# A change to a kernel

A Trainium2 kernel in raw Bass. Each change is traced through the code before it is run; then its result is given, and at the end why.

## The inputs

From the reference program:

~~~python
D_MODEL = 1024
BATCH = 1
SEQ = 256
DEPTH = 2
CHUNK = 64
N_MIXERS = 4
N_A = len(range(0, DEPTH, N_MIXERS))
N_B = len(range(1, DEPTH, N_MIXERS))
N_C = len(range(2, DEPTH, N_MIXERS))
N_D = len(range(3, DEPTH, N_MIXERS))
EPS = 1e-6
Q_BLOCK = 128
MLA_HEADS = 16
MLA_NOPE = 64
MLA_ROPE = 32
MLA_QK = MLA_NOPE + MLA_ROPE
MLA_V = 64
MLA_Q_RANK = 384
MLA_KV_RANK = 256
ROPE_BASE = 10000.0
ML_HEADS = 4
ML_QK = D_MODEL // 8
ML_V = D_MODEL // 4
GATE_CAP = 15.0
GLA_HEADS = 4
GLA_K = D_MODEL // 8
GLA_V = D_MODEL // 4
GLA_GATE_RANK = 16
GLA_TAU = 16.0
CONV_WIDTH = 31
D_FF = 4 * D_MODEL
N_A_LAYERS = DEPTH // 2
N_B_LAYERS = DEPTH - N_A_LAYERS
D_FF_2 = 2816
CONV_WIDTH_2 = 3
N_HEADS = 16
N_KV_GROUPS = 4
HEADS_PER_GROUP = N_HEADS // N_KV_GROUPS
HEAD_DIM = D_MODEL // N_HEADS
N_BRANCH = 3
CMP_BLOCK = 32
CMP_STRIDE = 16
CMP_HIDDEN = 2 * HEAD_DIM
SLC_BLOCK = 64
N_SELECT = 16
WINDOW = 512
N_BUCKETS = 32
MAX_EXACT = N_BUCKETS // 2
MAX_DISTANCE = 4096
NEG = -1e30
def setup_inputs(seed=0):
    out = dict(first_inputs(seed))
    for name, value in second_inputs(seed + 1).items():
        if name != "x":
            out[name + "_2"] = value
    return out
def setup_inputs(seed=0):
    import zlib
    import numpy as np
    out = dict(_drawn_inputs(seed))
    spreads = {}
    factors = {'norm_mix': 2.83,
     'mla_q_norm': 8.0,
     'mla_kv_norm': 8.0,
     'mla_q_gain': 8.0,
     'mla_k_gain': 8.0,
     'mlstm_head_norm': 6.938,
     'ffn1_norm_2': 8.0,
     'mix_norm_2': 3.63,
     'ffn2_norm_2': 21.486,
     'attn_q_norm_2': 27.336,
     'kv_norm_2': 26.603,
     'k_norm_2': 23.448,
     'cmp_pe_k_2': 106.845,
     'cmp_pe_v_2': 199.555,
     'rel_bias_2': 29.062}
    for name, (base, spread) in spreads.items():
        noise = np.random.default_rng([zlib.crc32(name.encode()), seed]).standard_normal(out[name].shape)
        drawn = base * np.exp(spread * noise) if base else spread * noise
        out[name] = __import__('jax').numpy.asarray(drawn.astype(out[name].dtype))
    for name, factor in factors.items():
        out[name] = (out[name] * factor).astype(out[name].dtype)
    return out
~~~

## The kernel

This version passes the check below. Parts that the changes do not touch are left out, as marked.

~~~python
from contextlib import ExitStack
import numpy as np
import concourse.bass as bass
from concourse import mybir
F32 = mybir.dt.float32
F32R = mybir.dt.float32r
ACT = mybir.ActivationFunctionType
ALU = mybir.AluOpType
AX_X = mybir.AxisListType.X
P = 128
S = 256
TB = S // P
# ... lines 13 to 21 left out
H, NOPE, ROPE, VD = 16, 64, 32, 64
QK = NOPE + ROPE
HALF = ROPE // 2
KQ, KKV = Q_RANK // P, KV_RANK // P
# ... lines 26 to 31 left out
G, HG, DH = 4, 4, 64
NC, CSTRIDE, CBLOCK = 15, 16, 32
# ... lines 34 to 66 left out
def constants():
# ... lines 68 to 71 left out
    put("blockdiag", np.kron(np.eye(2), np.ones((DH, DH))))
    put("causal", np.triu(np.ones((P, P))))
    put("select", np.kron(np.eye(MH), np.ones((1, P))))
# ... lines 75 to 82 left out
    hot[bucket, np.arange(2 * S)] = rel >= 0
    hot[BUCKETS] = np.where(rel < 0, NEG, 0.0)
    put("onehot", hot)
    freq = np.float32(10000.0) ** (-np.arange(HALF, dtype=np.float32) / np.float32(HALF))
    ang = (np.arange(S, dtype=np.float32)[:, None] * freq[None, :]).astype(np.float32)
    for name, f in (("cos", np.concatenate([np.cos(ang)] * 2, axis=1)), ("sin", np.concatenate([-np.sin(ang), np.sin(ang)], axis=1))):
        put(name, f.reshape(TB, P, ROPE).transpose(1, 0, 2).reshape(P, TB * ROPE))
    put("valid", (np.arange(S) >= CBLOCK - 1).astype(np.float32).reshape(TB, P).T)
    put("groups", np.kron(np.eye(G), np.ones((NC, 1))))
    at = CONST["onehot"]
    for tb in range(TB):
        c[QK + tb, at + tb * P:at + tb * P + 64] = 1.0
        c[QK + tb, at + S + tb * P + 64:at + S + (tb + 1) * P] = NEG
    return c
def build(nc, x_in, tiles, vecs, rows, consts, rel_bias, w1c_k, w1c_v, w2c_k, w2c_v, y_out):
    ctx = ExitStack()
    with ctx:
        def sb(name, shape, dt=F32):
            return ctx.enter_context(nc.sbuf_tensor(name, shape, dt))
        def sem(name):
            return ctx.enter_context(nc.semaphore(name))
        raw = [sb(f"raw{s}", [P, TILE]) for s in range(RING)]
        w_hi = [sb(f"w_hi{s}", [P, TILE], F32R) for s in range(RING)]
        w_lo = [sb(f"w_lo{s}", [P, TILE], F32R) for s in range(RING)]
        x = sb("x", [P, KD * S])
        scratch = sb("scratch", [P, 12 * S])
        half, fsum, sq = ([scratch[:, (4 * j + s) * S:(4 * j + s + 1) * S] for s in range(4)] for j in range(3))
        sil = [sb(f"sil{s}", [P, S]) for s in range(2)]
        vec = sb("vec", [P, N_VEC])
        row = sb("row", [P, N_ROW])
        con = sb("con", [P, N_CONST])
        ones = sb("ones", [P, P])
        eps = sb("eps", [P, 1])
        std = sb("std", [P, 64])
        rstd = sb("rstd", [P, 64])
        ssq = sb("ssq", [P, S])
        stdb = sb("stdb", [P, S])
        rb = sb("rb", [P, S])
        rs = sb("rs", [P, S])
        relb = sb("relb", [BUCKETS + 1, H])
        bias_row = sb("bias_row", [H, 2 * S])
        kT = sb("kT", [P, 4 * S])
        vtok = sb("vtok", [P, TB * 2 * G * (DH + 1) + P - DH - 1])
        kcT = sb("kcT", [P, G * NC])
        vc = sb("vc", [P, G * DH])
        sb("apart", [P, 120])
        with nc.sbuf_tensor("os", [P, KD * 2 * S], F32R) as os_:
            pass
        bias = sb("bias", [P, H * S])
        with nc.sbuf_tensor("w1c_all", [P, 2 * 16 * P], F32) as w1c_all:
            pass
        xs = sb("xs", [P, KD * 2 * S], F32R)
        sb("apart_h", [P, 128])
        with nc.sbuf_tensor("hs", [P, FF1 * 2 * S], F32R) as hs:
            pass
        arena = sb("arena", [P, FF1 * 2 * S])
        def part(at, n):
            return arena[:, at:at + n]
        psum = ctx.enter_context(nc.psum_tensor("psum", [P, 8 * BANK], F32))
        def bank(b, a=0, z=BANK, p=slice(None)):
            return psum[p, b * BANK + a:b * BANK + z]
        def const(name, a, z, p=slice(None)):
            at = CONST[name]
            return con[p, at + a:at + z]
        ident = const("ident", 0, P)
        STAT, RB = 4, 5
        tile_loaded = [sem(f"tile_loaded{s}") for s in range(RING)]
        hi_ready, lo_ready = sem("hi_ready"), sem("lo_ready")
        tile_done = sem("tile_done")
        out_read = sem("out_read")
        half_ready = sem("half_ready")
        vec_loaded, loaded = sem("vec_loaded"), sem("loaded")
        x_loaded = [sem(f"x_loaded{j}") for j in range(4)]
        n_gates = sem("n_gates")
        const_ready = sem("const_ready")
        ssq_ready = sem("ssq_ready")
        stat_done, std_ready = sem("stat_done"), sem("std_ready")
        sq_ready = sem("sq_ready")
        xhi_ready, xs_ready = sem("xhi_ready"), sem("xs_ready")
        hhi_ready, hs_ready = sem("hhi_ready"), sem("hs_ready")
# ... lines 163 to 168 stand in the diff
        head_sq, head_sum, head_std = sem("head_sq"), sem("head_sum"), sem("head_std")
        head_k, a_mask, a_rows, a_rope = sem("head_k"), sem("a_mask"), sem("a_rows"), sem("a_rope")
        cq_added = sem("cq_added")
        a_keys, pool_step = sem("a_keys"), sem("pool_step")
        a_st, a_turn, a_qkT, a_s, a_max, a_exp = (sem(f"a_{n}") for n in ("st", "turn", "qkT", "s", "max", "exp"))
        a_pT, a_pTs, a_pv, a_o = (sem(f"a_{n}") for n in ("pT", "pTs", "pv", "o"))
        o_turn = {n: sem(f"turn_{n}") for n in ("o_a", "o_m", "o_n")}
        m_gates, m_tanh, m_rows, m_at, m_cols, m_floor, m_bcd, m_st, m_logw, m_exp, m_ptd = (
            sem(f"m_{n}") for n in ("gates", "tanh", "rows", "at", "cols", "floor", "bcd", "st", "logw", "exp", "ptd"))
        m_one_, m_num, m_hd, m_sqd, m_stdd, m_gated = (sem(f"m_{n}") for n in ("one", "num", "hd", "sqd", "stdd", "gated"))
        c_loaded, c_loaded2, c_sqd, c_sum, c_std, c_bias, c_gelu, c_kc, c_kcsqd, c_kcss, c_kcstdd = (
            sem(f"c_{n}") for n in ("loaded", "loaded2", "sqd", "sum", "std", "bias", "gelu", "kc", "kcsqd", "kcss", "kcstdd"))
        c_flat_, c_swap, c_swapped = (sem(f"c_{n}") for n in ("flat", "swap", "swapped"))
        c_kn, c_kt, c_kT, c_hd, c_vcd, c_end = (sem(f"c_{n}") for n in ("kn", "kt", "kT", "hd", "vcd", "end"))
        n_gturn, n_sqd, n_sum, n_std_, n_root, n_scaled, n_turn, n_qTd, n_cs, n_clog, n_cexp, n_cTs, n_co = (
            sem(f"n_{n}") for n in ("gturn", "sqd", "sum", "std", "root", "scaled", "turn", "qTd", "cs", "clog", "cexp", "cTs", "co"))
        n_s, n_log, n_exp, n_pT, n_pTd, n_pv, n_od, n_added, n_oo = (
            sem(f"n_{n}") for n in ("s", "log", "exp", "pT", "pTd", "pv", "od", "added", "oo"))
        half0, hid0, sil0, n_half, n_hid, n_sil = {}, {}, {}, 0, 0, 0
        SCALED = ["down_0", "down_1", "out_0", "out_1", "out_2", "out_3"]
        for name, _, outs in STAGES:
            half0[name], hid0[name], sil0[name] = n_half, n_hid, n_sil
            kind = name.split("_")[0]
            if kind == "up":
                n_half += outs
            n_hid += {"up": outs, "glu": outs // 2, "cin": outs // 3}.get(kind, 0)
            n_sil += {"glu": outs // 2}.get(kind, 0)
        RES = [n for n, _, _ in STAGES if n.split("_")[0] in ("wo", "down", "out", "cout")]
        POOL_TILES = [(TILE0["uq"] + 2, TILE0["wo_a"] + RING), (TILE0["mv"] + RING, TILE0["wo_m"] + RING), (TILE0["nq"] + RING, TILE0["wo_n"] + RING)]
        DVE_TILES = [(0, POOL_TILES[0][0]), (POOL_TILES[0][1], POOL_TILES[1][0]), (POOL_TILES[1][1], POOL_TILES[2][0]), (POOL_TILES[2][1], N_TILES)]
        class Steps:
            def __init__(self):
                self.base, self.n = 0, 0
            def mark(self, ins):
                ins.then_inc(dve_step, 1)
                self.n += 1
                return self.base + self.n
        def at(t, start, n):
            return t[:, start:start + n] if isinstance(start, int) else t[:, bass.ds(start, n)]
        cqf = part(0, (KQ + KKV) * S)
        q_tok = part(2048, TB * H * QK)
        k_tok = part(2048 + 3072, TB * H * NOPE)
        v_tok = part(2048 + 5120, TB * H * (VD + 1))
        v3 = v_tok.rearrange("p (n c) -> p n c", c=VD + 1)
        o_tok = part(0, TB * H * VD)
        kr_tok = part(9248, TB * ROPE)
        ss = part(9312, 4 * H + 2)
        rope_t = [part(9408 + P * j, P) for j in range(2)]
        mscr = [part(9664 + 1024 * j, 1024) for j in range(3)]
        HEAD_SQ = [(k_tok[:, tb * 1024:(tb + 1) * 1024], NOPE, 2 * H + tb * H) for tb in range(TB)] + [(kr_tok, ROPE, 4 * H)]
        HEAD_SQ += [(q_tok[:, tb * 1536 + j * 768:tb * 1536 + (j + 1) * 768], QK, tb * H + j * 8) for j in range(2) for tb in range(TB)]
        prob = [part(9664 + 384 * j, 384) for j in range(2)]
        probT = [part(9664 + 768 + 384 * j, 384) for j in range(2)]
        q_st = [part(12736 + 768 * j, TB * 2 * QK) for j in range(2)]
        k_st = [part(12736 + 768 * j + 384, TB * 2 * QK) for j in range(2)]
        qkT = [part(14272 + 512 * j, 512) for j in range(2)]
        mx, nmx, rinv = ([part(15296 + 8 * j + 2 * u, TB) for u in range(4)] for j in range(3))
        turn_bank, score_bank = ([(OUT0["uv"] + j + k) % 4 for k in range(2)] for j in (0, 2))
        gq, gk = row[:, ROW["q_gain"]:ROW["q_gain"] + QK], row[:, ROW["k_gain"]:ROW["k_gain"] + QK]
        kr3 = kr_tok.rearrange("p (t h d) -> p t h d", t=TB, h=1)
        cos, sin = (con[:, CONST[n]:CONST[n] + TB * ROPE].rearrange("p (t d) -> p t d", t=TB) for n in ("cos", "sin"))
        def rotate(engine, then, v, heads):
            a, b = (t[:, 0:TB * heads * ROPE].rearrange("p (t h d) -> p t h d", t=TB, h=heads) for t in rope_t)
            c4, s4 = (t.unsqueeze(2).to_broadcast([P, TB, heads, ROPE]) for t in (cos, sin))
            engine.tensor_tensor(a, v, c4, ALU.mult)
            engine.tensor_tensor(b[:, :, :, 0:HALF], v[:, :, :, HALF:], s4[:, :, :, 0:HALF], ALU.mult)
            then(engine.tensor_tensor(b[:, :, :, HALF:], v[:, :, :, 0:HALF], s4[:, :, :, HALF:], ALU.mult))
            return engine.tensor_tensor(v, a, b, ALU.add)
        ASQ = part(2048, KD * S)
        def ahead(step, i, u, n):
            if not (isinstance(i, int) and 4 * i + u + n >= H):
                step(i + 1 if u + n >= 4 else i, (u + n) % 4)
        def heads_loop(engine, *steps_):
            def four(i):
                for u in range(4):
                    for step in steps_:
                        step(i, u)
            four(0)
            with engine.Fori(1, H // 4 - 1) as i:
                four(i)
# ... lines 249 to 333 left out
        def _(sp):
# ... lines 335 to 358 left out
        def _(pool):
            pool.memset(ones[:, :], 1.0).then_inc(const_ready, 1)
# ... lines 361 to 367 left out
            def stage(h, first):
                def cols(t, size):
# ... lines 370 to 374 left out
                then.n = first
                qs, ks = (t[h // 2 % 2].rearrange("p (t h d) -> p t h d", t=TB, h=2) for t in (q_st, k_st))
                rk = cols(rstd[:, 2 * H:4 * H], 1)
                gains = gq.unsqueeze(1).unsqueeze(1).to_broadcast([P, TB, 2, QK])
                pool.tensor_tensor(ks[:, :, :, 0:NOPE], cols(k_tok, NOPE), rk.to_broadcast([P, TB, 2, NOPE]), ALU.mult)
                pool.tensor_tensor(ks[:, :, :, NOPE:QK], kr3.to_broadcast([P, TB, 2, ROPE]), rk.to_broadcast([P, TB, 2, ROPE]), ALU.mult)
                then(pool.tensor_tensor(qs, cols(q_tok, QK), gains, ALU.mult))
                rotate(pool, then, qs[:, :, :, NOPE:QK], 2).then_inc(a_st, 1)
            pool.wait_ge(loaded, 16 * 3)
            for j in range(2):
                pool.tensor_copy(qkT[j][QK:QK + TB, :], const("onehot", 0, 2 * S, slice(QK, QK + TB))).then_inc(a_rows, 1)
# ... lines 386 to 423 left out
        def _(act):
# ... lines 425 to 442 left out
            def used(name, tiles_, first=0):
                for t in range(TILE0[name] + first, TILE0[name] + tiles_):
# ... lines 445 to 478 left out
            def up(name):
                t0, o0 = TILE0[name], OUT0[name]
                with act.Fori(0, FF1 // 4) as i:
                    for u in range(4):
# ... lines 483 to 488 left out
                        act.activation(at(hs, i * (8 * S) + u * 2 * S, S), fsum[b][:, :], ACT.Copy).then_inc(hhi_ready, 1)
            def glu(name, between=None):
                t0, o0 = TILE0[name], OUT0[name]
                between = between or {}
                def four(i):
                    for u in range(4):
# ... lines 495 to 498 left out
                        else:
                            act.activation(at(hs, i * (4 * S) + (u // 2) * 2 * S, S), fsum[(o0 + u) % 4][:, :],
# ... lines 501 to 509 left out
            def conv():
                name = "cin"
                t0, o0 = TILE0[name], OUT0[name]
                with act.Fori(0, KD // 4) as i:
                    for u in range(12):
                        split(t0 + u + RING, i * 3)
                        if u % 3 == 2:
                            m = u // 3
                            act.wait_ge(out_read, i * 12 + (o0 + u + 1))
                            act.activation(at(hs, i * (8 * S) + m * 2 * S, S), conv_y[m % 2], ACT.Copy).then_inc(hhi_ready, 1)
            def mla():
# ... lines 521 to 558 left out
                def turned(i, u):
                    act.wait_ge(a_turn, i * 4 + (u + 1))
                    act.activation(qkT[u % 2][0:QK, :], bank(turn_bank[u % 2], 0, 512, slice(0, QK)), ACT.Copy).then_inc(a_qkT, 1)
# ... lines 562 to 589 left out
            def mlstm():
# ... lines 591 to 599 left out
                act.activation(m_tf, m_nb, ACT.Ln, bias=ones[0:MH, 0:1]).then_inc(m_tanh, 1)
# ... lines 601 to 652 left out
            def other_rows(o):
                act.wait_ge(c_swap, o + 1)
                blk, g = c_blk[o // 2], 2 * (o % 2)
                act.activation(blk[0:DH, :, g + 1], by_step(bank(6 + o % 2, 0, S, slice(0, DH)), 0), ACT.Copy)
                act.activation(blk[DH:P, :, g], by_step(bank(6 + o % 2, 0, S, slice(DH, P)), 1), ACT.Copy).then_inc(c_swapped, 1)
# ... lines 658 to 811 left out
        def _(dve):
# ... lines 813 to 817 left out
            def take_lo(t, q=0):
# ... lines 819 to 821 left out
                if isinstance(q, int) and t + RING * q in (first for first, _ in DVE_TILES if first):
# ... lines 823 to 847 left out
            def plain(name, outs, dst, p=slice(None), lo=False, between=None):
# ... lines 849 to 856 left out
            def narrow(name, width, out_bank=None):
                b = OUT0[name] % 4
                dve.wait_ge(tile_done, TILE0[name] + 1)
                dve.tensor_copy(fsum[b][0:width, :], bank(out_bank or b, 0, S, slice(0, width))).then_inc(out_read, 1)
# ... lines 861 to 922 left out
            def h_lo(name, src, chunk, count):
                dve.wait_ge(hhi_ready, count)
                dve.tensor_tensor(at(hs, chunk + S, S), src, hi_of(at(hs, chunk, S)), ALU.subtract).then_inc(hs_ready, 1)
# ... lines 926 to 998 left out
            def mla():
# ... lines 1000 to 1008 left out
                first, second = (ASQ[:, 0:2 * KQ * S].rearrange("p (k s) -> p k s", s=KQ * S)[:, :, n * S:(n + 1) * S] for n in range(2))
                then(dve.tensor_tensor(first, first, second, ALU.add))
# ... lines 1011 to 1015 left out
                def head_sums(n):
                    src, d, first = HEAD_SQ[n]
                    w = src.shape[-1]
                    dve.wait_ge(head_sq, n + 1)
                    dve.tensor_reduce(ss[:, first:first + w // d], mscr[n % 3][:, 0:w].rearrange("p (n d) -> p n d", d=d), AX_X, ALU.add)\
# ... lines 1021 to 1043 left out
                dve.tensor_scalar(bias_row[:, :], bank(6, 0, 2 * S, slice(0, H)), -1.0, None, ALU.mult).then_inc(bias_done, 1)
# ... lines 1045 to 1079 left out
                def outputs(i, u):
# ... lines 1081 to 1083 left out
                    first = i * (4 * VD) + u * VD
                    o = o3[:, :, first:first + VD] if isinstance(i, int) else o3[:, :, bass.ds(first, VD)]
# ... lines 1086 to 1101 left out
            def mlstm():
# ... lines 1103 to 1105 left out
                for o, (dst, b) in enumerate(((m_ti, "b_i"), (m_tf, "b_f"))):
                    k = OUT0["mgate"] + o
                    dve.wait_ge(tile_done, TILE0["mgate"] + o + 1)
                    dve.tensor_tensor(dst, bank(k % 4, 0, S, slice(0, MH)), rb[0:MH, :], ALU.mult).then_inc(out_read, 1)
# ... lines 1110 to 1187 left out
            def nsa_kv():
# ... lines 1189 to 1206 left out
                for o in range(4):
# ... lines 1208 to 1212 left out
                    for e, own in enumerate((g, g + 1)):
                        rows = slice(e * DH, (e + 1) * DH)
# ... lines 1215 to 1237 left out
            def compressed():
# ... lines 1239 to 1244 left out
                for e in range(2):
                    rows = slice(e * DH, (e + 1) * DH)
# ... lines 1247 to 1252 left out
                dve.tensor_tensor(vc[0:n, :].rearrange("p (g d) -> p g d", g=G),
                                  bank(7, 0, DH, slice(0, n)).unsqueeze(1).to_broadcast([n, G, DH]),
                                  const("groups", 0, G, slice(0, n)).unsqueeze(2).to_broadcast([n, G, DH]), ALU.mult).then_inc(c_end, 1)
            def nsa():
# ... lines 1257 to 1281 left out
                def compressed_logits(g):
                    views = [(cl3[tb][:, 8 * g:8 * g + 8, 0:c], c, first) for tb, (c, first) in enumerate(((NC0, 9), (NC, 1)))]
                    for tb, (cl, c, first) in enumerate(views):
                        raw_ = bank(n_bank[tb], SIDE, BANK).rearrange("p (j x) -> p j x", j=4)[:, :, 0:2 * NC]
                        ins = dve.tensor_tensor(cl.rearrange("p (j e) c -> p j e c", e=2),
                                                raw_.rearrange("p j (e c) -> p j e c", e=2)[:, :, :, 0:c],
                                                b4[:, 8 * g:8 * g + 8, first:first + c, CSTRIDE - 1].rearrange("p (j e) c -> p j e c", e=2),
                                                ALU.add)
                    then(ins)
                    for tb, (cl, c, _) in enumerate(views):
                        ins = dve.tensor_reduce(cmx3[:, tb, 8 * g:8 * g + 8], cl, AX_X, ALU.min)
                    then(ins)
                    for tb, (cl, c, _) in enumerate(views):
# ... lines 1295 to 1299 left out
                def compressed_scales(g):
                    dve.wait_ge(n_cexp, 2 * g + 2)
                    mine = slice(8 * g, 8 * g + 8)
                    for tb, c in enumerate((NC0, NC)):
                        ins = dve.tensor_reduce(crs3[:, tb, mine], cl3[tb][:, mine, 0:c], AX_X, ALU.add)
                    then(ins)
                    then(dve.reciprocal(crs3[:, :, mine], crs3[:, :, mine]))
                    then(dve.tensor_tensor(csc3[:, :, mine], crs3[:, :, mine], gate4[:, :, mine, 0], ALU.mult))
                    valid = const("valid", 0, TB).unsqueeze(2).to_broadcast([P, TB, 8])
                    then(dve.tensor_tensor(csc3[:, :, mine], csc3[:, :, mine], valid, ALU.mult))
                def compressed_outputs(g, tb):
                    if g:
                        dve.wait_ge(n_oo, 4)
                    src = psum[:, 0:4 * BANK].rearrange("p (b c) -> p b c", b=4)[:, :, SIDE:].rearrange("p b (e d) -> p b e d", e=2)
                    dve.tensor_tensor(n_oc[:, tb * 512:(tb + 1) * 512].rearrange("p (b e d) -> p b e d", b=4, e=2), src,
                                      csc3[:, tb, 8 * g:8 * g + 8].rearrange("p (b e) -> p b e", b=4).unsqueeze(3).to_broadcast([P, 4, 2, DH]),
                                      ALU.mult).then_inc(n_co, 1)
                def logits(k, e):
                    h = 2 * k + e
                    dve.wait_ge(n_s, h + 1)
                    if k >= 2:
                        dve.wait_ge(n_exp, h - 3)
                    for tb, (a, z) in enumerate([(0, P), (P, 3 * P)]):
                        table = bias[:, h * S + (P if tb == 0 else 0):(h + 1) * S]
                        for br in range(2):
                            m = 2 * tb + br
                            ins = dve.tensor_tensor_reduce(out=n_l[h % 4][:, br * 384 + a:br * 384 + z], in0=bank(n_bank[2 * e + br], a, z), in1=table,
                                                           scale=1.0, scalar=3.0e38, op0=ALU.add, op1=ALU.min,
                                                           accum_out=n_mn[h % 4][:, m:m + 1])
                    ins.then_inc(n_log, 1)
                def outputs(k, e):
                    h = 2 * k + e
                    dve.wait_ge(n_pv, h + 1)
                    pv = bank(6 + e).rearrange("p (n c) -> p n c", c=P)
                    ri, sc = n_ri[h % 4], n_sc[h % 4]
                    then(dve.reciprocal(ri.unsqueeze(2), pv[:, :, DH:DH + 1]))
                    then(dve.tensor_tensor(sc.rearrange("p (t b) -> p t b", b=2), ri.rearrange("p (t b) -> p t b", b=2),
                                           gate4[:, :, h, 1:3], ALU.mult))
                    if h >= 4:
                        dve.wait_ge(n_added, h - 3)
                    dve.tensor_tensor(n_br[h % 4].rearrange("p (n d) -> p n d", d=DH), pv[:, :, 0:DH],
                                      sc.unsqueeze(2).to_broadcast([P, 4, DH]), ALU.mult).then_inc(n_od, 1)
                dve.tensor_scalar(n_nr, rstd[:, 0:TB], -1.0, None, ALU.mult).then_inc(n_root, 1)
                then(dve.tensor_scalar(n_nr8, rstd[:, 0:TB], -DH ** -0.5, None, ALU.mult))
                dve.memset(n_cl[0], 0.0)
                dve.memset(n_cpT, 0.0)
                evacuate(0)
                query_sums(0)
                query_scales(0)
                dve.wait_ge(bias_in, 16 * (P // COPIES))
                evacuate(1)
                logits(0, 0)
                query_sums(1)
                narrow("ngate", 3 * H, 6)
                dve.wait_ge(n_cs, TB)
                compressed_logits(0)
                logits(0, 1)
                query_scales(1)
                for k in range(PAIRS):
                    if k + 1 < PAIRS:
                        logits(k + 1, 0)
                        dve.wait_ge(n_s, 2 * k + 4)
                        g, step = divmod(k + 1, 4)
                        if step == 0:
                            compressed_logits(g)
                        if step == 1:
                            compressed_turned(g)
                        if step >= 2:
                            compressed_outputs(g, step - 2)
                    if k:
                        outputs(k - 1, 0)
                    if k + 1 < PAIRS:
                        logits(k + 1, 1)
                    if k:
                        outputs(k - 1, 1)
                    if k == 0:
                        gates()
                    if k % 4 == 0:
                        compressed_scales(k // 4)
                out_lo("o_n", range(2))
# ... lines 1380 to 1385 stand in the diff
                rest_x(lo_part(xs, k), x[:, k * S:(k + 1) * S], vec[:, g:g + 1], hi_part(xs, k), k + 1)
                if k == 1:
                    take_lo(0)
            take_lo(1)
            def squares(chunks, others, out=None):
                a, b = (ASQ[:, r[0] * S:r[1] * S] for r in (chunks, others))
                return dve.tensor_tensor(a if out is None else out, a, b, ALU.add)
            dve.wait_ge(sq_ready, 4)
            then(squares((0, 2), (2, 4)))
            take_lo(2)
            dve.wait_ge(sq_ready, KD)
            then(squares((4, 6), (6, 8)))
            then(squares((0, 2), (4, 6)))
            squares((0, 1), (1, 2), ssq[:, :]).then_inc(ssq_ready, KD + 1)
            take_lo(3)
            take_lo(4)
            norm("mix_0")
            mla()
            residual_one("wo_a")
            norm("ffn_0")
            up("up_0")
            residual("down_0", 4)
            norm("mix_1")
            mlstm()
            residual_one("wo_m")
            norm("ffn_1")
            up("up_1")
            residual("down_1", 4)
            norm("pre_0")
            glu("glu_0")
            residual("out_0", FF2_TILES)
            norm("mid_0")
            conv()
            residual_one("cout")
            norm("post_0")
            glu("glu_1")
            residual("out_1", FF2_TILES)
            norm("kvn")
            nsa_kv()
            glu("glu_2", {0: keys, 6: keys_turned, 11: compression_bias, 17: compressed})
            residual("out_2", FF2_TILES)
            norm("mid_1")
            nsa()
            residual_one("wo_n")
            norm("post_1")
            glu("glu_3")
            residual("out_3", FF2_TILES)
        @block.tensor
        def _(pe):
            def odd_matmul(b=7):
                pe.matmul(bank(b, 448, 508), const("blockdiag", 0, P), ones[:, 0:60], start=True, stop=True)
            def narrow_product(out_bank, lhs, k, src, first, last, inside=None):
                s, c = lhs
                x_hi, x_lo = src[:, k * 2 * S:k * 2 * S + S], src[:, k * 2 * S + S:(k + 1) * 2 * S]
                out = bank(out_bank, 0, S)
                pe.matmul(out, w_hi[s][:, c:c + P], x_hi, start=first, stop=False)
                pe.matmul(out, w_hi[s][:, c:c + P], x_lo, start=False, stop=False)
                if inside:
                    inside()
                return pe.matmul(out, w_lo[s][:, c:c + P], x_hi, start=False, stop=last)
            def sums(name):
                if name == "cq":
                    pe.wait_ge(cq_added, 1)
                    for tb in range(TB):
                        for k, col in ((0, 4), (KQ, 6)):
                            ins = pe.matmul(bank(STAT, col + tb, col + tb + 1), ASQ[:, k * S + tb * P:k * S + (tb + 1) * P], ones[:, 0:1],
                                            start=True, stop=True)
                else:
                    pe.wait_ge(ssq_ready, SSQ0[name] + KD + 1)
                    if name == "mix_0":
                        pe.wait_ge(const_ready, 3)
                    if name in TO_ROWS:
                        ins = pe.matmul(bank(RB, 0, S), ones[:, :], ssq[:, :], start=True, stop=True)
                    if name in TO_COLUMNS:
                        for tb in range(TB):
                            ins = pe.matmul(bank(STAT, tb, tb + 1), ssq[:, tb * P:(tb + 1) * P], ones[:, 0:1], start=True, stop=True)
                ins.then_inc(stat_done, 1)
            def feature(name, outs, xs_name, src=xs, norm_=None, between=None, norm_at=0, odd=False):
                between = between or {}
                t0, o0 = TILE0[name], OUT0[name]
# ... lines 1466 to 1561 left out
            def turn_narrow(name, width):
                pe.wait_ge(out_read, OUT0[name] + 1)
                f = fsum[OUT0[name] % 4][0:width, :]
                for tb in range(TB):
                    ins = pe.transpose(bank(7, tb * width, (tb + 1) * width), f[:, tb * P:(tb + 1) * P], const("ident", 0, width, slice(0, width)))
# ... lines 1567 to 1579 left out
            def mla():
# ... lines 1581 to 1584 left out
                pe.matmul(bank(6, 0, 2 * S, slice(0, H)), relb[:, :], const("onehot", 0, 2 * S, slice(0, BUCKETS + 1)), start=True, stop=True)\
# ... lines 1586 to 1589 left out
                def turn(i, u):
# ... lines 1591 to 1594 left out
                    for n, src in enumerate((q_st, k_st)):
                        src = src[u // 2].rearrange("p (t h d) -> p t h d", t=TB, h=2)
                        for tb in range(TB):
                            at_ = (n * TB + tb) * P
                            ins = pe.transpose(bank(turn_bank[u % 2], at_, at_ + P, slice(0, QK)), src[:, tb, u % 2, :], ident)
# ... lines 1600 to 1632 left out
                warm(8, 6)
# ... lines 1634 to 1647 left out
            def mlstm():
# ... lines 1649 to 1655 left out
                def scores(h):
                    if h >= 2:
                        pe.wait_ge(m_logw, h - 1)
                    pe.matmul(bank(4 + h % 2, 0, S), const("select", h * P, (h + 1) * P, slice(0, MH)), m_ng, start=True, stop=True)\
# ... lines 1660 to 1711 left out
            def compressed():
# ... lines 1713 to 1717 left out
                pe.matmul(bank(7, 0, DH, slice(0, G * NC)), c_hid[1], w2c[1][:, 0:DH], start=True, stop=True).then_inc(c_vcd, 1)
# ... lines 1719 to 1721 left out
            def nsa():
# ... lines 1723 to 1731 left out
                def compressed_scores(g):
                    for j in range(4):
                        for tb in range(TB):
                            at_ = (4 * g + j) * S + tb * P
                            ins = pe.matmul(bank(n_bank[tb], SIDE + j * 32, SIDE + j * 32 + 2 * NC), n_qTa[:, at_:at_ + P],
# ... lines 1737 to 1739 left out
                def compressed_turn(g):
                    pe.wait_ge(n_cexp, 2 * g + 2)
                    for tb in range(TB):
                        for j in range(2):
                            cols = (2 * g + j) * G * NC
                            pe.transpose(bank(2 * tb + j, SIDE, BANK, slice(0, G * NC)), n_cl[tb][:, cols:cols + G * NC], ident)
# ... lines 1746 to 1750 left out
                def score(k, e, br, q0, q1, k1, at_):
                    rows = slice(e * DH, (e + 1) * DH)
                    key0 = (br * 2 + k % 2) * S
                    return pe.matmul(bank(n_bank[2 * e + br], at_, at_ + k1), n_qTa[rows, k * S + q0:k * S + q1],
# ... lines 1755 to 1765 left out
                    if step >= 2:
                        compressed_values(g, step - 2)
                    for block in BLOCKS:
                        for e in range(2):
                            ins = score(k, e, *block)
                            if block == BLOCKS[-1]:
                                ins.then_inc(n_s, 1)
                def turn_probs(k, e):
                    h = 2 * k + e
                    pe.wait_ge(n_exp, h + 1)
                    for br in range(2):
                        if h:
                            pe.wait_ge(n_pTd, 2 * h + br - 1)
                        if h == 4:
                            pe.wait_ge(n_qTd, 4)
                        for n in range(3):
                            col = br * 384 + n * P
                            ins = pe.transpose(bank(4 + br, n * P, (n + 1) * P), n_p[e][:, col:col + P], ident)
                        ins.then_inc(n_pT, 1)
                def values(k, e):
                    h, w = 2 * k + e, (2 * k + e) % G
                    pe.wait_ge(n_pTd, 2 * h + 2)
                    if k:
                        pe.wait_ge(n_od, h - 1)
                    if h == 1:
                        pe.wait_ge(n_gates, 1)
                    for tb, blocks in enumerate((((0, 0),), ((1, 0), (2, 1)))):
                        for br in range(2):
                            at_ = (2 * tb + br) * P
                            for n, (block, sb_) in enumerate(blocks):
                                first_v = ((sb_ * 2 + br) * G + w) * (DH + 1)
                                ins = pe.matmul(bank(6 + e, at_, at_ + P), n_pTs[h % 4][:, br * 384 + block * P:br * 384 + (block + 1) * P],
                                                vtok[:, first_v:first_v + P], start=n == 0, stop=n == len(blocks) - 1)
                    ins.then_inc(n_pv, 1)
                def first_scores(e):
                    for block in BLOCKS:
                        ins = score(0, e, *block)
                    ins.then_inc(n_s, 1)
                def gate_product():
                    t = TILE0["ngate"]
                    pe.wait_ge(lo_ready, t + 1)
                    for k in range(KD):
                        ins = narrow_product(6, (t % RING, k * P), k, xs, k == 0, k == KD - 1)
                    ins.then_inc(tile_done, 1)
                token_major("nq", 2, KD, xs_name="mid_1", norm_="mid_1", between={13: lambda: turn_queries(0)})
                pe.wait_ge(c_end, 2)
                pe.wait_ge(n_qTd, 2)
                first_scores(0)
                gate_product()
                pe.wait_ge(out_read, OUT0["nq"] + 4)
                pe.wait_ge(n_log, 1)
                compressed_scores(0)
                first_scores(1)
                turn_narrow("ngate", 3 * H).then_inc(n_gturn, 1)
                for k in range(PAIRS):
                    if k == 0:
                        turn_probs(0, 0)
                    if k == 1:
                        values(0, 0)
                    if k + 1 < PAIRS:
                        scores(k + 1)
                    if k == 2:
                        turn_queries(1)
                        values(1, 0)
                    if k:
                        turn_probs(k, 0)
                    if k > 2:
                        values(k - 1, 0)
                    if k == PAIRS - 1:
                        pe.wait_ge(n_log, H)
                        turn_outputs("o_n", no_tok, (n_oo, 1), range(2))
                    if k == 2:
                        values(1, 1)
                    turn_probs(k, 1)
                    if k not in (0, 2):
                        values(k - 1, 1)
                values(PAIRS - 1, 0)
                values(PAIRS - 1, 1)
                turn_outputs("o_n", no_tok, (n_oo, 1), range(2, 4))
            def turn_others(name, src, ready):
# ... lines 1846 to 1856 stand in the diff
            residual("down_0", FF1 // BLK, FF1, hs, after(hs_ready, hid0["up_0"]))
            mlstm()
            residual_one("wo_m", os_, after(xs_ready, XS0["o_m"]),
                         {3: lambda: turn_outputs("o_m", m_h, (m_gated, 2), [4, 5, 6]),
                          4: lambda: turn_outputs("o_m", m_h, (m_gated, 2), [7])})
            feature("up_1", FF1, "ffn_1", norm_="ffn_1", odd=True)
            residual("down_1", FF1 // BLK, FF1, hs, after(hs_ready, hid0["up_1"]))
            feature("glu_0", 2 * FF2, "pre_0", norm_="pre_0", odd=True)
            residual("out_0", FF2_TILES, FF2, hs, after(hs_ready, hid0["glu_0"]))
            feature("cin", 3 * KD, "mid_0", norm_="mid_0", odd=True)
            residual_one("cout", hs, after(hs_ready, hid0["cin"]), odds=False)
            feature("glu_1", 2 * FF2, "post_0", norm_="post_0", odd=True)
            residual("out_1", FF2_TILES, FF2, hs, after(hs_ready, hid0["glu_1"]))
            nsa_kv()
            feature("glu_2", 2 * FF2, "pre_1", os_, between={2: lambda: swap_rows(3), 6: keys_turned, 10: compress, 13: compressed, 15: compressed_sums})
            residual("out_2", FF2_TILES, FF2, hs, after(hs_ready, hid0["glu_2"]))
            nsa()
            residual_one("wo_n", os_, after(xs_ready, XS0["o_n"]), {c: lambda c=c: turn_outputs("o_n", no_tok, (n_oo, 1), [c + 4]) for c in range(KD - 4)})
            feature("glu_3", 2 * FF2, "post_1", norm_="post_1", odd=True)
            residual("out_3", FF2_TILES, FF2, hs, after(hs_ready, hid0["glu_3"]))
def feature_tiles(w):
    k, m = w.shape[0] // P, w.shape[1] // P
    per = -(-k // BLK)
    out = np.zeros((m, P, per * BLK, P), np.float32)
    out[:, :, :k] = w.reshape(k, P, m, P).transpose(2, 1, 0, 3)
    return out.reshape(m, P, per, TILE).transpose(0, 2, 1, 3).reshape(m * per, P, TILE)
def token_tiles(w):
    k, g = w.shape[0] // P, w.shape[1] // 512
    out = np.zeros((-(-k * g // 2) * 2, P, 512), np.float32)
    out[:k * g] = w.reshape(k, P, g, 512).transpose(2, 0, 1, 3).reshape(k * g, P, 512)
    return out.reshape(-1, 2, P, 512).transpose(0, 2, 1, 3).reshape(-1, P, TILE)
def by_rows(w):
    return np.ascontiguousarray(w.reshape(-1, P, w.shape[1]).transpose(1, 0, 2).reshape(P, -1))
def narrow_tile(w):
    out = np.zeros((P, KD, P), np.float32)
    out[:, :, :w.shape[1]] = w.reshape(KD, P, -1).transpose(1, 0, 2)
    return out.reshape(1, P, TILE)
def interleave(*ws):
    k = ws[0].shape[0]
    return np.stack([w.reshape(k, -1, P) for w in ws], axis=2).reshape(k, -1)
_OUT = ((D, S), "float32")
def kernel(**inputs):
    import concourse.bacc as bacc
    from concourse.bass_utils import run_bass_kernel_spmd
    a = {n: np.asarray(v) for n, v in inputs.items()}
    heads = np.array([g * HG + hg for hg in range(HG) for g in range(G)])
    w_ukv = a["mla_w_ukv"][0].reshape(KV_RANK, H, NOPE + VD)
    w_dkv = a["mla_w_dkv"][0]
    m_in, w_if = a["mlstm_w_in"][0], a["mlstm_w_if"][0]
    mqk = 2 * MH * MQK
    kv = a["w_kv_2"].reshape(D, 3, 2, G, DH)
    wq = a["attn_w_q_2"][0]
    glu, out, mlp1, mlp2 = {}, {}, a["ffn_w1"], a["ffn_w2"]
    for n, (which, layer) in enumerate((("ffn1", 0), ("ffn2", 0), ("ffn1", 1), ("ffn2", 1))):
        w = a[f"{which}_w_in_2"][layer]
        glu[n] = feature_tiles(interleave(w[:, :FF2 * P], w[:, FF2 * P:]))
        out[n] = feature_tiles(a[f"{which}_w_out_2"][layer])
    w_cin = a["conv_w_in_2"][0]
    stream = [
        feature_tiles(a["mla_w_dq"][0]), feature_tiles(w_dkv[:, :KV_RANK]), narrow_tile(w_dkv[:, KV_RANK:]),
        token_tiles(w_ukv[:, :, :NOPE].reshape(KV_RANK, -1)), token_tiles(a["mla_w_uq"][0]),
        token_tiles(w_ukv[:, :, NOPE:].reshape(KV_RANK, -1)), feature_tiles(a["mla_w_o"][0]),
        feature_tiles(mlp1[0]), feature_tiles(mlp2[0]),
        narrow_tile(w_if[:, :MH]), narrow_tile(w_if[:, MH:]), feature_tiles(m_in[:, :mqk]),
        token_tiles(m_in[:, mqk:mqk + MH * MV]), token_tiles(m_in[:, mqk + MH * MV:]), feature_tiles(a["mlstm_w_o"][0]),
        feature_tiles(mlp1[1]), feature_tiles(mlp2[1]),
        glu[0], out[0], feature_tiles(interleave(w_cin[:, D:2 * D], w_cin[:, 2 * D:], w_cin[:, :D])),
        feature_tiles(a["conv_w_out_2"][0]), glu[1], out[1],
        token_tiles(kv[:, 1:, :, :, :].transpose(0, 2, 1, 3, 4).reshape(D, -1)),
        feature_tiles(kv[:, 0].reshape(D, -1)), glu[2], out[2],
        token_tiles(wq[:, :H * DH].reshape(D, H, DH)[:, heads].reshape(D, -1)),
        narrow_tile(wq[:, H * DH:].reshape(D, H, 3)[:, heads].reshape(D, -1)),
        feature_tiles(a["attn_w_o_2"][0].reshape(H, DH, D)[heads].reshape(D, D)), glu[3], out[3],
    ]
    tiles = np.concatenate(stream)
    assert tiles.shape[0] == N_TILES
    vecs = np.zeros((P, N_VEC), np.float32)
    def put(name, v):
        v = v.reshape(-1, min(P, v.shape[-1])).T
        vecs[:v.shape[0], VEC[name]:VEC[name] + v.shape[1]] = v
# ... lines 1937 to 1958 left out
~~~

## The check

Each version is built for the chip and then run in the instruction-level simulator with its race detector on. The run must end, and the outputs must be finite and agree with the reference within bounds. A version can fail by a data race, a semaphore race, a deadlock, NaN or inf, wrong values, a read of memory that it has not written, or a refusal by the build. The simulator fills memory that was never written with NaN and refuses most reads of bytes that still belong to an earlier tile.

## Change 1, to the kernel above

~~~diff
--- before.py
+++ after.py
@@ -163,6 +163,7 @@
         sil_ready, sil_scaled = sem("sil_ready"), sem("sil_scaled")
         x_ready = sem("x_ready")
         dve_step = sem("dve_step")
+        filler_ready = sem("filler_ready")
         stored = sem("stored")
         row_ready = sem("row_ready")
         bias_done, bias_out, bias_in = sem("bias_done"), sem("bias_out"), sem("bias_in")
@@ -1380,6 +1381,7 @@
                 outputs(PAIRS - 1, 0)
                 outputs(PAIRS - 1, 1)
                 out_lo("o_n", range(2, KD))
+            dve.memset(hs[:, 5120:6144], 0.0).then_inc(filler_ready, 1)
             dve.wait_ge(vec_loaded, 16)
             for k in range(KD):
                 g = VEC["mix_0"] + k
@@ -1846,11 +1848,34 @@
                 return {c: lambda c=c: turn_outputs(name, src, ready, [c + 3]) for c in range(KD - 3)}
             def after(event, first):
                 return lambda c: (event, first + c + 1)
+            def odd_matmul_of(t, b=6):
+                pe.matmul(bank(b, 448, 508), t[:, :], t[:, 0:60], start=True, stop=True)
             def warm(n, b=7):
                 for _ in range(n):
                     pe.matmul(bank(b, 0, P), ones[:, :], ones[:, :], start=True, stop=True)
             pe.wait_ge(const_ready, 1)
-            warm(24)
+            warm(12)
+            pe.wait_ge(filler_ready, 1)
+            first = 5136
+            def filler(n, gap, cols=P, width=S, at_=0):
+                w0, m0 = first + at_, first + 256 + at_ + gap
+                for _ in range(n):
+                    pe.matmul(bank(7, 0, width, slice(0, cols)), hs[:, w0:w0 + cols], hs[:, m0:m0 + width], start=True, stop=True)
+            for gap in range(0, P, 16):
+                filler(9, gap)
+                odd_matmul_of(ones)
+                filler(9, gap)
+            for gap in range(0, P, 16):
+                filler(7, gap, width=2 * S)
+                odd_matmul_of(ones)
+                filler(7, gap, width=2 * S)
+            for gap in range(0, P, 32):
+                for _ in range(4):
+                    filler(1, gap, width=2 * S)
+                    filler(1, gap)
+            filler(9, 80, cols=64)
+            filler(7, 80, cols=64, width=2 * S)
+            filler(9, 80, cols=96)
             mla()
             residual_one("wo_a", os_, after(xs_ready, XS0["o_a"]), {0: lambda: turn_outputs("o_a", o_tok, (a_o, H - 1), [6]), 1: lambda: turn_outputs("o_a", o_tok, (a_o, H), [7])})
             feature("up_0", FF1, "ffn_0", norm_="ffn_0", odd=True)
~~~

### Trace

1. The diff, hunk by hunk.
 - Semaphores: adds `filler_ready`.
 - DVE, before `dve.wait_ge(vec_loaded, 16)`: `dve.memset(hs[:, 5120:6144], 0.0).then_inc(filler_ready, 1)`, which touches 1024 columns of the F32R tensor `hs`.
 - PE: adds `odd_matmul_of`, writing bank 6 columns 448:508 from `ones`.
 - PE: `warm(24)` becomes `warm(12)`, on bank 7.
 - PE: adds `wait_ge(filler_ready, 1)`, the helper `filler` (bank 7, operands from `hs`), three loops over `gap`, and three calls with `cols` 64, 64 and 96. All of it stands ahead of `mla()`.

2. Does the semaphore count still fit? The printed declarations come to: 7 up to `loaded`, 4 of `x_loaded`, 19 more through `bias_in`, 10 through `pool_step`, 10 more of `a_`, 3 turns, 17 of `m_`, 20 of `c_` and 22 of `n_`. That is 112, plus RING. The core has 256, of which some are reserved, so one more fits unless RING is large, and each ring slot holds three 4 KiB tiles.

3. Who waits and who increments `filler_ready`? The only increment is the DVE memset, by 1, and the only wait is PE's `wait_ge(filler_ready, 1)`. There is no clear among the lines of the change. No second increment can meet the wait, so that semaphore is unambiguous.

4. Can the new wait close a cycle? The memset is traced after the function definitions and before the DVE's first visible wait, `dve.wait_ge(vec_loaded, 16)`. It depends on nothing. PE waits on `const_ready`, which the pool raises with its first instruction, and then on `filler_ready`. Neither producer waits on PE. PE then simply starts `mla()` later, and engines waiting on `tile_done` or `stat_done` wait longer without a cycle.

5. Which bytes does `hs` own? `hs` is allocated, its context closes, and `arena = sb("arena", [P, FF1 * 2 * S])` takes the same place. FF1 follows from D_FF / 128 = 32, so both have 32 * 512 = 16384 columns of 4 bytes. Columns 5120:6144 lie inside. This alias is how later stages already use `hs` next to `part(...)`.

6. Indices of the filler. `first` = 5136.
 - Weights at gap 0: 5136:5264.
 - Moving at gap 0, width 256: 5392:5648.
 - A middle trip, gap 64, width 512: 5456:5968.
 - The last, gap 112, width 512: 5504:6016.
 - Third loop: gaps 0, 32, 64, 96, ending at 5488 + 512 = 6000.
 - Tail: gap 80, 5472:5984, with weights 5136:5200 or 5136:5232.
 Every read lies in 5120:6144, so the memset covers all of it. No NaN from unwritten memory can be read.

7. Is any early writer in those columns? Among the printed parts are: `cqf` 0:1280, `ASQ` 2048:4096, `q_tok` 2048:5120, `k_tok` 5120:7168, `v_tok` from 7168. The early squares go to `ASQ`, ending at 4096, below 5120. `q_tok` ends exactly at 5120. Only `k_tok` overlaps. The lines of ACT and pool that run first are partly left out, and nothing printed targets 5120:6144 at the start.

8. Could `k_tok` be written while the filler still reads zeros, or before the memset lands? `k_tok` takes the up-projected keys, which are products of PE computed inside `mla()`. An evacuation has to wait for a PE completion. The Trainium skill's PSUM page says matmuls start and complete in program order, and that an increment attached to the matmul fires on completion. So a `tile_done` from a matmul behind the fillers implies that all filler reads are finished. The memset is ordered too: memset, `filler_ready`, PE, `tile_done`, the writer. The write-after-write and write-after-read pairs both have a chain.

9. Does the zero data leak into a result? `k_tok` is TB * H * NOPE = 2048 columns, all evacuated before `head_sq` reads them. The evacuating lines are left out, but their coverage is not altered by the change. Later uses of `hs` by `up`, `glu` and `conv` write their hi and lo parts before they signal `hhi_ready` and `hs_ready`. A zero left there earlier is harmless.

10. PSUM bank 7. The output is `bank(7, 0, width, slice(0, cols))`. Width 512 fp32 is exactly one 2 KiB bank. Each filler has `start=True, stop=True`, so it overwrites, and `warm` already writes this bank from the same engine. The first other use of bank 7 follows on PE in order. A matmul with `first_mm` clears the bits over the bank and its quadrants. Does this break an open group? None is open before `mla()`.

11. PSUM bank 6. `odd_matmul_of(ones)` uses `ones[:, :]` as [128,128] and `ones[:, 0:60]`, giving [128,60] into columns 448:508. Shapes agree. `ones` is fp32 on both sides and was waited for with `const_ready`. The next printed writer of bank 6 is the `relb` matmul into columns 0:512 with `start=True` on PE, and its reader is DVE's `bias_row` evacuation after it. Is another engine in bank 6 or 7 at the start? DVE's printed start sequence is the memset, `rest_x`, `take_lo` and `squares`, all on SBUF operands. So no collision shows.

12. Operand rules for the fillers. Both operands come from `hs`, F32R with F32R, so dtypes match; the output is fp32 in PSUM. Stationary widths are 128, 64 and 96 (at most 128), and moving widths 256 and 512 (at most 512). The output starts at partition 0 in all cases, and 64 or 96 partitions are whole quadrants. Offsets are multiples of 4 bytes.

13. Is an F32R memset on DVE accepted? `hs` is declared F32R, and DVE already writes this tensor with `tensor_tensor` in `h_lo`, while ACT writes it with Copy. A memset with an F32R output is new in the printed code: `dve.memset(n_cl[0], 0.0)` and `n_cpT` have their dtypes in lines not shown. The Trainium skill does not say whether memset may carry this dtype. The value 0.0 is exact in any rounding, and a producer that writes as F32R is what an F32R matmul would expect. This remains the one open point, a possible refusal at build.

14. Neighbours on DVE. The next instruction is a wait, then `rest_x` on `xs`, `x` and `vec`, which share no bytes with `hs` at 5120. No same-engine hazard comes from the memset. On PE, fillers follow one another writing the same bank, in queue order, in one full-height row tile, so the row-tile rule does not apply.

15. Name clashes. `first = 5136` is set in the PE function. `after(event, first)` has its own parameter, and `narrow_product` takes its own as an argument. Could an unseen closure read `first` from the outer scope? The new binding is local to the PE body; `narrow_product` names it as a parameter, and `values` uses `first_v`. `filler` reads it as intended. `warm(8, 6)` inside `mla()` still finds `warm`. `gap` and `_` collide with nothing printed.

16. Instruction volume: 8 * 18 + 8 * 14 + 4 * 8 + 25 = 313 fillers and 16 odd matmuls. All sit in straight-line code, well short of a time limit.

17. Weighing. The riskiest new access is the PE read of `hs[:, 5136:6016]`, aliased with `k_tok`. It is closed in front by `pe.wait_ge(filler_ready, 1)` and behind by PE's in-order completion ahead of `tile_done`. The results of banks 6 and 7 are overwritten before use. What stays is the F32R memset, which could be refused at build; no printed line shows that it is. The forecast is a pass, with H as the residual risk.

Verdict before the run: it passes the check (chance of passing: 77 in 100).

### Result

The version was refused by the build.

~~~text
AssertionError: memset: ap has dtype dt.float32r, which MEMSET cannot write (the compiler back end fails NEFF generation with NCC_IXCG864, an ISA check); memset a float32 bitcast of the access pattern instead, ap.bitcast(dt.float32), which fills it with the constant's float32 bits (a float32r matmul truncates the low 12 mantissa bits of whatever the tile holds)
  line 1981, in kernel: build(nc, *args, y)
  line 812, in build: @block.vector
  line 1384, in _: dve.memset(hs[:, 5120:6144], 0.0).then_inc(filler_ready, 1)
~~~

## Trying a fix

Step 13 found this fault: the message refuses `dve.memset(hs[:, 5120:6144], 0.0)` because `hs` is float32r, which MEMSET cannot write. The repair has to fill the same 1024 columns through a float32 view, keeping the F32R matmul operands and `filler_ready`.

~~~diff
--- before.py
+++ after.py
@@ -1382,5 +1382,5 @@
                 outputs(PAIRS - 1, 1)
                 out_lo("o_n", range(2, KD))
-            dve.memset(hs[:, 5120:6144], 0.0).then_inc(filler_ready, 1)
+            dve.memset(hs[:, 5120:6144].bitcast(F32), 0.0).then_inc(filler_ready, 1)
             dve.wait_ge(vec_loaded, 16)
             for k in range(KD):
~~~

The view keeps the 1024 four-byte columns and gives MEMSET a dtype that it can write; zero has the same bits in both formats. The count, the wait and the filler ranges stay as traced. The remaining risks are a check on what produced an F32R operand, and an early access to the aliased `arena` or a bank clash in left-out lines, which the refusal hid. These weigh less than the direct cure. Chance of passing: 85 in 100.

The patched version passed the check.

The run confirms that the float32 view is accepted and that no fault was hidden behind the refusal for the check; the patched version was not run on a chip. The patch cures the fault and gives up no part of the change: the same bytes are zeroed, and the increment and the fillers stay. The risks that the forecast left over, a producer check and a clash in left-out lines, did not show.

## Why change 1 failed

What decides is the dtype of the access pattern that the instruction is given, not the bytes that it fills: MEMSET cannot write float32r. The rule comes from the build's message.

Before the change, the printed writers of `hs` were other instructions, such as `tensor_tensor` in `h_lo` and the activation Copy in `up`, so this rule did not touch them. The message's remark on the low 12 mantissa bits costs nothing here, because every bit of 0.0 is zero.

On a chip. The build refuses this version, so no program exists and nothing reaches a chip.

The trace in hindsight. Step 13 stood at the right place: it rightly called a memset with an F32R output new in the printed code, and left the question open. The writes by `tensor_tensor` in `h_lo` and by ACT's Copy, which it set beside the memset, are legal but say nothing about MEMSET. Step 17 then ranked the refusal as a residual risk.

The printed code gave grounds for more weight: `F32R` in the declaration of `hs`, no earlier memset of a tensor seen to be F32R, and `pool.memset(ones[:, :], 1.0)` on a tensor with the default F32. That makes the memset a new pairing of instruction and dtype; the rule itself had to be known. The patched version passed with the remaining hunks as they stood, so the trace's forecast failed on this one pairing.

To carry over. When a change adds a memset, look up the dtype of the access pattern that it writes, which is the tensor's declared dtype unless a bitcast changes it: MEMSET cannot write float32r, even where `tensor_tensor` or an activation Copy writes the same tensor. The fill can go through `.bitcast(F32)`; a float32r matmul then truncates the low 12 mantissa bits of the constant, which changes nothing for zero.
